# A change to a kernel

A Trainium2 kernel in raw Bass. Each change is traced through the code before it is run; then its result is given, and at the end why.

## The inputs

From the reference program:

~~~python
D_MODEL = 2048
BATCH = 1
SEQ = 512
DEPTH = 2
DEC_BATCH = 8
DEC_SEQ = 1
PAST_LEN = 4096
PAGE_SIZE = 128
HEAD_DIM = 128
H_HG = 4
H_ML = 6
H_RT = 6
W_HG = H_HG * HEAD_DIM
W_ML = H_ML * HEAD_DIM
W_RT = H_RT * HEAD_DIM
D_MIX = W_HG + W_ML + W_RT
CONV_W = 4
HG_CHUNK = 16
CHUNK = 64
ROPE_BASE = 10000.0
EPS = 1e-6
COL_SIZES = (W_HG, W_HG, W_HG,
             W_ML, W_ML, W_ML, H_ML, H_ML,
             W_RT, W_RT, W_RT,
             D_MIX)
N_IN = sum(COL_SIZES)
kernel_name = 'hymba_hgrn2_mlstm_retnet_step'
_drawn_inputs = setup_inputs
def setup_inputs(seed: int = 0) -> dict:
    key = jax.random.key(seed)
    ks = jax.random.split(key, 24)
    def nrm(k, shape, s):
        return s * jax.random.normal(k, shape, dtype=jnp.float32)
    return {
        'x_prompt': nrm(ks[0], (BATCH, SEQ, D_MODEL), 1.0),
        'x_sample': nrm(ks[1], (DEC_BATCH, DEC_SEQ, D_MODEL), 1.0),
        'state_hgrn': nrm(ks[2], (DEPTH, DEC_BATCH, H_HG, HEAD_DIM, HEAD_DIM), 0.5),
        'state_mlstm_C': nrm(ks[3], (DEPTH, DEC_BATCH, H_ML, HEAD_DIM, HEAD_DIM), 0.5),
        'state_mlstm_n': nrm(ks[4], (DEPTH, DEC_BATCH, H_ML, HEAD_DIM), 0.5),
        'state_mlstm_m': nrm(ks[5], (DEPTH, DEC_BATCH, H_ML), 1.0),
        'state_mlstm_conv': nrm(ks[6], (DEPTH, DEC_BATCH, CONV_W - 1, 2 * W_ML), 1.0),
        'state_ret': nrm(ks[7], (DEPTH, DEC_BATCH, H_RT, HEAD_DIM, HEAD_DIM), 0.5),
        'c_prompt': nrm(ks[8], (BATCH, D_MODEL), 1.0),
        'c_sample': nrm(ks[9], (DEC_BATCH, D_MODEL), 1.0),
        'g_norm': 1.0 + nrm(ks[10], (DEPTH, D_MODEL), 0.02),
        'w_ada': nrm(ks[11], (DEPTH, D_MODEL, 3 * D_MODEL), 0.5 * D_MODEL ** -0.5),
        'b_ada': nrm(ks[12], (DEPTH, 3 * D_MODEL), 0.02),
        'w_in': nrm(ks[13], (DEPTH, D_MODEL, N_IN), D_MODEL ** -0.5),
        'hgrn_lb': nrm(ks[14], (DEPTH, W_HG), 1.0),
        'mlstm_conv_w': nrm(ks[15], (DEPTH, CONV_W, 2 * W_ML), CONV_W ** -0.5),
        'mlstm_conv_b': nrm(ks[16], (DEPTH, 2 * W_ML), 0.02),
        'mlstm_b_i': nrm(ks[17], (DEPTH, H_ML), 0.1),
        'mlstm_b_f': jnp.linspace(3.0, 6.0, H_ML, dtype=jnp.float32)[None, :] + nrm(ks[18], (DEPTH, H_ML), 0.1),
        'mlstm_skip': 1.0 + nrm(ks[19], (DEPTH, W_ML), 0.02),
        'w_gn': 1.0 + nrm(ks[20], (DEPTH, D_MIX), 0.02),
        'w_out': nrm(ks[21], (DEPTH, D_MIX, D_MODEL), D_MIX ** -0.5),
        'g_final': 1.0 + nrm(ks[22], (D_MODEL,), 0.02),
    }
def setup_inputs(seed=0):
    import zlib
    import numpy as np
    out = dict(_drawn_inputs(seed))
    spreads = {}
    factors = {'mlstm_skip': 8.0, 'w_gn': 8.0, 'g_final': 2.826}
    for name, (base, spread) in spreads.items():
        noise = np.random.default_rng([zlib.crc32(name.encode()), seed]).standard_normal(out[name].shape)
        drawn = base * np.exp(spread * noise) if base else spread * noise
        out[name] = __import__('jax').numpy.asarray(drawn.astype(out[name].dtype))
    for name, factor in factors.items():
        out[name] = (out[name] * factor).astype(out[name].dtype)
    return out
~~~

## The kernel

This version passes the check below. Parts that the changes do not touch are left out, as marked.

~~~python
from contextlib import ExitStack
import numpy as np
import concourse.bass as bass
from concourse import mybir
F32 = mybir.dt.float32
F32R = mybir.dt.float32r
U8 = mybir.dt.uint8
ALU = mybir.AluOpType
ACT = mybir.ActivationFunctionType
P = 128
DEPTH, D, T, NS, HD = 2, 2048, 512, 8, 128
KB = D // P
TOK = T + NS
HALF = TOK // 2
QUART = TOK // 4
CH = 128
NC = T // CH
H_HG, H_ML, H_RT = 4, 6, 6
NH = H_HG + H_ML + H_RT
# ... lines 20 to 25 left out
CONV_W = 4
PAD = CONV_W - 1
# ... lines 28 to 30 left out
LEVELS = 7
# ... lines 32 to 61 left out
GR = 98
KINDS = ["rt"] + ["hg"] * H_HG + ["ml"] * H_ML + ["rt"] * (H_RT - 1)
FIRST_ML = KINDS.index("ml")
BASE = {"hg": 0, "ml": H_HG, "rt": H_HG + H_ML}
# ... lines 66 to 105 left out
def program(nc, x_cols, c_cols_d, prm_d, w_tiles, wo_tiles, w_gates, ada_first, conv_cols, st_hg, st_c, st_n, st_m, st_conv, st_rt,
# ... lines 107 to 109 left out
    with ExitStack() as ctx:
        def sb(name, *shape, dt=F32):
            return ctx.enter_context(nc.sbuf_tensor(name, list(shape), dt))
        def sem(name):
            return ctx.enter_context(nc.semaphore(name))
        pj = ctx.enter_context(nc.psum_tensor("pj", [P, 4, 512], F32))
        mx = ctx.enter_context(nc.psum_tensor("mx", [P, 4, 512], F32))
        cst = sb("cst", P, N_CST)
        lmask = sb("lmask", P, LEVELS * 128, dt=U8)
        with nc.sbuf_tensor("rows", [P, 2 * KB * TOK], F32) as rows_t:
# ... lines 120 to 126 left out
        xv = sb("xv", P, 2 * (PAD + TOK) + 3 * TOK)
        x0, x1 = xv[:, 0:PAD + TOK], xv[:, PAD + TOK:2 * (PAD + TOK)]
# ... lines 129 to 143 left out
        ss2 = sb("ss", P, 2, NS, HD)
        apart = sb("apart", P, 3, 4 * 32)
        big = lev[:, 4:6, :].rearrange("p a b -> p (a b)")
# ... lines 147 to 155 left out
        cvk = sb("cvk", P, 2, PAD + NS)
        sr = sb("sr", P, 3, HD)
        sw = sb("sw", P, HD)
        gcol = sb("gcol", P, H_ML, 4, NC)
        gsb = sb("gsb", P, H_ML, NS)
# ... lines 161 to 168 left out
        gate_at = (levf[:, LEVELS * T - 512:LEVELS * T], gate_b, rope_t[:, 0:512], rope_t[:, 512:1024])
# ... lines 170 to 180 left out
        gs = sb("gs", P, H_ML, 3)
        g8 = sb("g8", H_ML, 12, NS)
        g4 = sb("g4", H_ML, 4, NC)
# ... lines 184 to 189 stand in the diff
        ident = cst[:, C_ID:C_ID + 128]
        ones = cst[:, C_ONE:C_ONE + 128]
        pair = cst[0:GR, C_PAIR:C_PAIR + 2]
# ... lines 193 to 221 left out
        taken = sem("taken")
        out_added = sem("out_added")
        head_done = sem("head_done")
        ps = {n: sem("p_" + n) for n in ("score", "tr", "u", "o", "back", "ostr")}
        vs = {n: sem("v_" + n) for n in ("qk", "a", "chain", "ss", "ho", "blk", "lev", "pred",
                                         "conv_q", "conv_k", "ls", "lsz", "r", "qd", "osc", "nrow", "kw", "d1", "var")}
        as_ = {n: sem("a_" + n) for n in ("vt", "kt", "sr", "apart", "l1", "kk", "cvk",
                                          "dt", "lg", "silu", "lgz", "z", "rs")}
        gsem = {n: sem("g_" + n) for n in ("proj", "both", "rows", "a1", "v1", "a2", "tr", "col", "v2")}
# ... lines 231 to 236 stand in the diff
        half_done = sem("half_done")
        xrow = rows_t[:, 0:4 * D].rearrange("p (b d) -> p b d", b=4)
        half_h = KB * TOK // 2
        srow = rows_t[0:NS, 2 * half_h + D:2 * half_h + 2 * D]
        piece_at = [rows_t[:, kb * TOK:kb * TOK + D] for kb in range(0, 2 * KB, 4)] + [xv[:, 0:D], spare_t[:]]
# ... lines 242 to 253 left out
        def fin_rows(i):
            return slice(0, NS if FIN[i][0] == 4 else P)
        def fin_freed(e, i):
            e.wait_ge(fin_dve if i % 2 else fin_act, i // 2 + 1)
        def scorec(l, h, x):
            per = [LEVELS + 1 if k == "hg" else 1 for k in KINDS]
            return l * sum(per) + sum(per[:h]) + x
        def fold(m):
            if m == 0:
                return t3[:, 0:T]
            if m == LEVELS:
# ... lines 265 to 283 left out
        def gate_piece(j):
            whole = (ss2[:, 1].rearrange("p s v -> p (s v)"), ss2[:, 0].rearrange("p s v -> p (s v)"), None, xv[:, 0:2 * ADA_N],
                     levf[:, 0:2 * ADA_N], levf[:, 2 * ADA_N:4 * ADA_N], levf[:, 4 * ADA_N:6 * ADA_N],
                     xv[:, 2 * (PAD + TOK):2 * (PAD + TOK) + 2 * ADA_N])[j]
            if whole is None:
# ... lines 289 to 292 left out
        def head_of(l, h):
            kind = KINDS[h]
            i = KINDS[:h].count(kind)
            return kind, i, i + l * COUNT[kind], l * NH + h, l * TILES + 4 * h
        def same_parity(g):
            l, h = divmod(g, NH)
            return sum(KINDS[x % NH] == KINDS[h] and x % 2 == g % 2 for x in range(g + 1))
        def o_ready(e, l, kb):
            if kb < LOW_FIRST:
                e.wait_ge(o_lo_first, l * LOW_FIRST + kb + 1)
            else:
# ... lines 304 to 309 stand in the diff
        @block.sync
        def _(e):
            def load(t, par, src):
# ... lines 313 to 318 left out
            def first_tiles(l, tiles=(0, 1)):
                for j in tiles:
                    e.dma_start(raw[:, 2 * j:2 * j + 2, :].rearrange("p a b -> p (a b)"),
                                column_tile(l, COLS[KINDS[0]][j])).then_inc(raw_in[j], 16)
# ... lines 323 to 330 left out
            for j in range(4):
                ks = slice(j * KB // 4, (j + 1) * KB // 4)
# ... lines 333 to 336 left out
            for p in range(FIRST_PIECES):
                first_piece(p)
                if p == 11:
                    e.dma_start(levf[:, 0:LEVELS * 128], lm_d).then_inc(lm_in, 16)
                if p == 7:
                    load(2, 0, column_tile(0, COLS[KINDS[0]][2]))
            for l in range(DEPTH):
# ... lines 344 to 348 left out
                e.dma_start(m6[:], st_m[l].rearrange("b h -> h b"), allow_slow_non_contiguous=True).then_inc(gates_in, 16)
                e.dma_start(conv_old[l], st_conv[l, :, 1:PAD, :]).then_inc(stored, 16)
                state = {"hg": (st_hg, hg_s), "ml": (st_c, c_s), "rt": (st_rt, rt_s)}
                def fetch(h):
                    kind, i, n, g, _t = head_of(l, h)
                    e.wait_ge(stored, 16 * stores_before(g - 1 if h else g))
                    e.wait_ge(head_done, g)
                    e.dma_start(ss2[:, g % 2], state[kind][0][l, :, i].rearrange("b k v -> k b v")).then_inc(state_in[g % 2], 16)
                    if kind == "ml":
                        e.dma_start(cvc2[:, g % 2].rearrange("p j r -> p (j r)"), conv_cols[l, i]).then_inc(hist_in[g % 2], 16)
                        for s in range(2):
                            e.dma_start(nr2[s:GR:32, g % 2, :], st_n[l, s::2, i, :]).then_inc(nrow_in[g % 2], 16)
                    if kind == "rt" and g:
                        e.dma_start(hc2[:, g % 2, :], hc_d[i]).then_inc(hc_in[g % 2], 16)
                def store(h):
                    kind, i, n, g, _t = head_of(l, h)
                    if h == FIRST_ML:
                        e.dma_start(m_p[l].rearrange("b h -> h b"), g4[:, 3, NC - 1:NC],
                                    allow_slow_non_contiguous=True).then_inc(stored, 16)
                        e.dma_start(m_s[l].rearrange("b h -> h b"), g8[:, 3, :],
                                    allow_slow_non_contiguous=True).then_inc(stored, 16)
                    if kind == "ml":
                        e.wait_ge(as_["cvk"], n + 1)
                        e.dma_start(conv_new[l, i], cvk[:].rearrange("p j r -> p (j r)")).then_inc(stored, 16)
                    e.wait_ge(vs["ss"], g + 1)
                    e.dma_start(state[kind][1][l, :, i].rearrange("b k v -> k b v"), ss2[:, g % 2]).then_inc(stored, 16)
                    if kind == "ml":
                        e.wait_ge(vs["nrow"], n + 1)
                        for s in range(2):
                            e.dma_start(n_s[l, s::2, i, :], nr2[s:GR:32, g % 2, :]).then_inc(stored, 16)
                        e.dma_start(n_p[l, 0, i:i + 1].rearrange("h d -> d h"), st[:, NC - 1, HD:HD + 1],
                                    allow_slow_non_contiguous=True).then_inc(stored, 16)
# ... lines 381 to 389 left out
                for h in range(NH):
# ... lines 391 to 394 left out
                    if kind == "ml":
# ... lines 396 to 401 left out
                        e.dma_start(dt[:], rows_kept[l, i, :].partition_broadcast(P)).then_inc(rows_in, 16)
                        e.dma_start(iw, rows_kept[l, H_ML + i, :].partition_broadcast(P)).then_inc(rows_in, 16)
                    load(t + 3, 1, column_tile(l, COL_Z + slot * HD))
                    if h == 0:
                        if l == 0:
                            e.wait_ge(piece_used, FIRST_PIECES)
                            e.dma_start(hc2[:, 0, :], hc_d[0]).then_inc(hc_in[0], 16)
                            c0 = COLS[KINDS[1]][0]
# ... lines 410 to 415 left out
                    def gate_load(x):
# ... lines 417 to 419 left out
                        if session == 0:
                            e.wait_ge(head_done, l * NH + FIRST_ML + 1)
# ... lines 422 to 432 left out
                    if h == FIRST_ML + H_ML - 1:
                        e.wait_ge(gate_used, l * SESSIONS[0] + SESSIONS[l])
                        e.dma_start(rope_t, rope_d).then_inc(rope_in, 16)
# ... lines 436 to 441 stand in the diff
                            load(t + 4 + j, j, column_tile(l, c0))
                        else:
                            load(t + 4 + j, j, wo_tiles[l, j])
# ... lines 445 to 448 left out
                def y_load(n):
                    if n < 2:
                        e.wait_ge(vs["qk"], (l + 1) * NH)
                    elif n < 6:
                        e.wait_ge(head_done, (l + 1) * NH + 1)
# ... lines 454 to 464 left out
                def ada_loads(first, quarters):
                    if l:
                        return first
                    upto = min(2 * sum(ada_quarter(p) < quarters for p in range(ADA_PAIRS)) + ADA_SLOTS, 2 * ADA_PAIRS)
# ... lines 469 to 549 left out
        def _(e):
# ... lines 551 to 560 left out
            def tr(out, src, n):
                return e.transpose(out, src, cst[0:n, C_ID:C_ID + n])
# ... lines 563 to 574 left out
            for l in range(DEPTH):
# ... lines 576 to 594 left out
                def gate_session(h, x):
# ... lines 596 to 598 left out
                    e.wait_ge(head_done, l * NH + h + 1)
# ... lines 600 to 644 left out
                def tile_wait(t, j, g):
                    e.wait_ge(lo_done, t + 1)
                    e.wait_ge(taken, g * 4 + (j + 1))
# ... lines 648 to 673 left out
                def by_pass(t, par, hooks):
                    e.wait_ge(hi_done, t + 1)
                    e.wait_ge(taken, 3)
# ... lines 677 to 767 left out
                def gate_rows_project():
                    e.wait_ge(head_done, l * NH + 2)
# ... lines 770 to 777 left out
                def forget_rows():
# ... lines 779 to 782 left out
                    last.then_inc(gsem["rows"], 1)
                def gate_columns():
                    e.wait_ge(gsem["v2"], l + 1)
                    e.wait_ge(head_done, l * NH + FIRST_ML)
                    for what, rows in enumerate((g_u, g_src, g_floor)):
                        for c in range(NC):
                            tr(mx[:, 1, (what * NC + c) * 8:(what * NC + c) * 8 + H_ML], rows[:, c * CH:(c + 1) * CH], H_ML)
# ... lines 790 to 793 left out
                    e.matmul(mx[:, 3, 64:64 + H_ML * NS], cst[0:H_ML, C_ONE:C_ONE + 128], g_diag[:, 64:64 + H_ML * NS],
                             start=True, stop=True).then_inc(gsem["tr"], 1)
                def hooks_of(h):
                        kind, i, n, g, t = head_of(l, h)
# ... lines 798 to 804 stand in the diff
                        def v_rows():
                            e.wait_ge(taken, ht(g, 2))
                            for c in range(NC):
                                tr(mx[:, 1, c * HD:(c + 1) * HD], v[:, c * CH:(c + 1) * CH], P)
# ... lines 809 to 815 stand in the diff
                                e.wait_ge(vs["a"], g + 1)
                            else:
                                e.wait_ge(vs["qk"], g + 1)
# ... lines 819 to 826 stand in the diff
                                e.wait_ge(taken, ht(g, 2))
                            if kind == "ml":
                                e.wait_ge(as_["dt"], n + 1)
                                e.wait_ge(vs["qd"], n + 1)
                            for c in range(NC):
                                last = e.matmul(mx[:, 0, c * CH:(c + 1) * CH], k[:, c * CH:(c + 1) * CH],
                                                q[:, c * CH:(c + 1) * CH], start=True, stop=True)
                            last.then_inc(ps["score"], 1)
                        def level_scores(vs_range):
                            def run():
                                for lv in vs_range:
                                    if lv < 0:
                                        e.wait_ge(as_["kk"], n + 1)
                                        e.wait_ge(taken, ht(g, 1))
                                    else:
                                        e.wait_ge(vs["lev"], n * LEVELS + (lv + 1))
                                    if lv >= 3:
                                        e.wait_ge(vs["pred"], n * (LEVELS + 1) + (lv - 2))
                                    bank = (lv + 1) % 4
                                    for c in range(NC):
                                        for b in range(1 if lv + 1 == LEVELS else 2):
                                            s0 = c * CH + 64 * b
                                            t0_ = s0 + 64 if lv + 1 == LEVELS else s0
                                            key = k if lv < 0 else kdec(lv)
                                            query = x1[:, PAD + t0_:PAD + t0_ + 64] if lv < 0 else qd[:, t0_:t0_ + 64]
                                            last = e.matmul(mx[64 * b:64 * b + 64, bank, 64 * c:64 * c + 64],
                                                            key[:, s0:s0 + 64], query, start=True, stop=True)
                                    last.then_inc(ps["score"], 1)
# ... lines 855 to 871 stand in the diff
                            w = HD + 1 if kind == "ml" else HD
                            for c in range(NC):
                                out = mx[:, c, 0:w]
                                last = e.matmul(out, a[:, c, :], vt[:, c, 0:w], start=True, stop=(c == 0))
                                if c:
                                    last = e.matmul(out, qd[:, c * CH:(c + 1) * CH], st[:, c - 1, 0:w], start=False, stop=True)
                            if kind == "ml":
                                for j in range(4):
                                    r = slice(32 * j, 32 * j + 2)
                                    last = e.matmul(mx[:, j, 256:512], ones[r, :], q_pairs[r, :], start=True, stop=True)
                            else:
                                qs = x1[:, PAD + T:PAD + TOK] if kind == "hg" else q[:, T:TOK]
                                for j in range(4):
                                    last = e.matmul(mx[32 * j:32 * j + 2, 3, 256:512], qs[:, 2 * j:2 * j + 2],
                                                    ss[:, 2 * j:2 * j + 2, :].rearrange("p s v -> p (s v)"),
                                                    start=True, stop=True)
                            last.then_inc(ps["o"], 1)
                        def ml_os():
# ... lines 890 to 892 left out
                            last.then_inc(ps["ostr"], 1)
                        def back():
                            e.wait_ge(vs["ho"], g + 1)
                            for c in range(NC):
                                tr(mx[:, 2, c * CH:(c + 1) * CH], ho[:, c, :], P)
                            tr(mx[:, 3, 0:GR], hos[0:GR, :], GR).then_inc(ps["back"], 1)
                        if kind == "hg":
                            own = ({}, {2: (level_scores((-1, 0)),),
                                        **{lv + 2: (level_scores((lv,)),) for lv in range(1, 6)}},
                                   {0: (level_scores((6,)),), 2: (rows,), 4: (states_u,), 7: (outputs,)})
                            return own, {5: (back,)}
                        if kind == "ml" and session_of(h, 0) >= SESSIONS[l]:
                            return ({}, {}, {2: (scores, rows), 5: (states_u,)}), {0: (outputs,), 3: (ml_os,), 7: (back,)}
                        if kind == "ml":
# ... lines 907 to 913 stand in the diff
                    if h == 1:
                        own[0][4 if g == 1 else 1] = (gate_rows_project,)
                        own[0][7 if g == 1 else 4] = (forget_rows,)
# ... lines 917 to 934 left out
                def out_part(n, part):
                    if part == 0:
# ... lines 937 to 939 left out
                        else:
                            e.wait_ge(taken, (l + 1) * NH * 4 + n + 1)
# ... lines 942 to 1028 left out
        def _(e):
            def act(out, in_, func, **kw):
                return e.activation(out, in_, func, **kw)
            e.preload_act_table_set("natural_log_exp_and_others")
            e.drain().then_inc(taken, 2)
# ... lines 1034 to 1042 left out
            def high(t, half, par, used=True):
# ... lines 1044 to 1046 left out
                act(high_of(t), raw[:, 2 * par:2 * par + 2, :].rearrange("p a b -> p (a b)"), ACT.Copy).then_inc(hi_done, 1)
            def high_o(l, kb):
                act(hh[:, kb, :], o[:, kb, :], ACT.Copy).then_inc(o_hi, 1)
            def norm(n):
# ... lines 1051 to 1056 left out
                act(t3[:], t3[:], ACT.Exp, scale=-0.5).then_inc(rs_made, 1)
            def block_take(u):
# ... lines 1059 to 1062 left out
                act((qd, dt)[u % 2][:, 0:n], mx[:, 2 + u % 2, 0:n], ACT.Copy).then_inc(block_taken, 1)
            def ada_take(n, at, banks, before):
# ... lines 1065 to 1067 left out
                act(at[n % 2][:, 0:512], banks[:, n % 2, :], ACT.Copy).then_inc(ada_taken, 1)
            for l in range(DEPTH):
# ... lines 1070 to 1092 left out
                if l:
                    e.wait_ge(lb_diff, 1)
                    act(lbc[:, 2, :], lbc[:, 2, :], ACT.Exp, scale=-1.0)
# ... lines 1096 to 1099 left out
                def gate_logs():
# ... lines 1101 to 1106 left out
                    e.wait_ge(gsem["rows"], l + 1)
                    act(g_f.rearrange("p (b t) -> p b t", b=2), mx[0:H_ML, 1:3, 0:HALF], ACT.Copy)
# ... lines 1109 to 1111 left out
                    act(g_log, g_log, ACT.Exp, scale=-1.0)
                    e.drain()
                    act(g_log, g_log, ACT.Ln, bias=1.0).then_inc(gsem["a1"], 1)
                def gate_exps():
# ... lines 1116 to 1118 left out
                    act(g_floor[:, 0:T], g_floor[:, 0:T], ACT.Exp, scale=-1.0)
                    act(g4[:, 2, :], g4[:, 2, :], ACT.Exp)
                    act(g8[:, 0:2, :], g8[:, 4:6, :], ACT.Exp)
                    act(g8[:, 2, :], g8[:, 3, :], ACT.Exp, scale=-1.0).then_inc(gsem["a2"], 1)
# ... lines 1123 to 1129 stand in the diff
                            for b in range(2):
                                cs = slice(b * HALF, (b + 1) * HALF)
                                last = act(dst[:, off + b * HALF:off + (b + 1) * HALF], src[b][:, 0:HALF],
                                           ACT.Copy, scale=scale)
                                if swapped is not None:
# ... lines 1135 to 1140 stand in the diff
                                high(t0 + 3, (t0 + 3) // 2 + 1, 1)
# ... lines 1142 to 1160 stand in the diff
                                    last = act(kt[:, c, :], mx[:, 2, c * HD:(c + 1) * HD], ACT.Copy, scale=gcol[:, i, 1, c:c + 1])
                            else:
# ... lines 1163 to 1168 stand in the diff
                            act(dst, dst, ACT.Exp, scale=-1.0)
                            e.drain()
                            return act(dst, dst, ACT.Ln, bias=1.0)
                        def silu(dst, src, name, count):
                            e.wait_ge(vs[name], n + 1)
                            log1p_exp(dst, src).then_inc(as_["lg"], 1)
                            e.wait_ge(vs["ls"], count)
                            act(dst, dst, ACT.Exp).then_inc(as_["silu"], 1)
                        if kind == "rt":
                            if g:
                                take(0, x0, PAD, swapped=t3)
# ... lines 1180 to 1186 stand in the diff
                            take(0, x0, PAD)
                            e.wait_ge(vs["r"], n + 1)
                            act(dt[:], dt[:], ACT.Exp).then_inc(as_["dt"], 1)
                            silu(t3[:], t1[:], "conv_q", 2 * n + 1)
                            take(1, x1, PAD)
                            silu(t4[:], t2[:], "conv_k", 2 * n + 2)
                            e.wait_ge(stored, 16 * stores_before(g))
                            act(cvk[:], xv[:, 0:2 * (PAD + TOK)].rearrange("p (j t) -> p j t", j=2)[:, :, T:T + PAD + NS],
                                ACT.Copy).then_inc(as_["cvk"], 1)
                            take(2, v, 0)
                            rows("ml")
                        else:
                            take(0, x0, PAD)
                            f = x0[:, PAD:PAD + TOK]
                            e.drain()
                            log1p_exp(t1[:], f).then_inc(as_["l1"], 1)
                            e.wait_ge(vs["d1"], n + 1)
                            act(t3[:], t2[:], ACT.Exp)
                            if g:
                                e.wait_ge(ps["back"], g)
                            act(k[:], t4[:], ACT.Exp, bias=lbc[:, 1, i:i + 1]).then_inc(as_["kk"], 1)
                            if h == 1:
                                gate_logs()
# ... lines 1210 to 1216 stand in the diff
                            for kb in range(12):
                                e.wait_ge(z_quarter, 3 * l + kb // 4 + 1)
                                high_o(l, kb)
                        take(3, z, 0)
                        e.drain()
                        log1p_exp(zw[:], z[:]).then_inc(as_["lgz"], 1)
# ... lines 1223 to 1228 left out
                        act(rstd[:], rstd[:], ACT.Exp, scale=-0.5).then_inc(as_["rs"], 1)
                        e.wait_ge(vs["lsz"], g + 1)
                        act(zw[:], zw[:], ACT.Exp).then_inc(as_["z"], 1)
                for h in range(NH):
                    head(h)
                e.wait_ge(head_done, (l + 1) * NH + 1)
# ... lines 1235 to 1243 left out
            for half in range(2):
# ... lines 1245 to 1252 left out
                for i in range(FIN_EARLY * half, len(FIN) if half else FIN_EARLY, 2):
                    b, r = FIN[i][0], fin_rows(i)
                    e.wait_ge(fin_t, i + 1)
                    act(fin_out(i), fin_bank(i)[r], ACT.Copy, scale=sm[r, b:b + 1]).then_inc(fin_act, 1)
        @block.vector
        def _(e):
            def tt(out, a_, b_, op):
                return e.tensor_tensor(out, a_, b_, op)
# ... lines 1261 to 1264 left out
            def bc(ap, axis, n):
                return ap.unsqueeze(axis).broadcast_to([*ap.shape[:axis], n, *ap.shape[axis:]])
# ... lines 1267 to 1282 left out
            e.sem_inc(head_done, 1)
# ... lines 1284 to 1302 left out
            for l in range(DEPTH):
# ... lines 1304 to 1331 left out
                for part, (first, count) in enumerate(FIRST_BLOCKS if l == 0 else ((0, 8), (8, 8))):
# ... lines 1333 to 1373 left out
                    if l == 0 and part == 1:
                        e.wait_ge(lm_in, 16)
                        ts(lmask[:], levf[:, 0:LEVELS * 128], 0.5, None, ALU.is_gt).then_inc(lm_taken, 1)
# ... lines 1377 to 1432 left out
                def gate_copies():
                    e.wait_ge(gsem["tr"], l + 1)
# ... lines 1435 to 1455 left out
                for h in range(NH):
# ... lines 1457 to 1461 left out
                        ss, hc, nr = ss2[:, g % 2], hc2[:, g % 2], nr2[:, g % 2]
# ... lines 1463 to 1466 left out
                        def blocks(src, dst):
                            tt(dst.rearrange("p (s d) -> p s d", s=2), bc(src, 1, 2), bc(pair, 2, HD), M)
                        def rope(j, dst, nth):
                            e.wait_ge(taken, ht(g, nth))
# ... lines 1471 to 1489 left out
                        if kind == "rt":
# ... lines 1491 to 1499 left out
                            e.drain().then_inc(vs["qk"], 1)
                            gate_sums(h)
                            e.wait_ge(ps["score"], scorec(l, h, 1))
# ... lines 1503 to 1505 left out
                        elif kind == "ml":
# ... lines 1507 to 1514 left out
                            e.wait_ge(taken, ht(g, 0))
                            e.wait_ge(hist_in[g % 2], 16 * same_parity(g))
                            conv(0, t1, "conv_q")
                            e.wait_ge(as_["lg"], 2 * n + 1)
                            log_sigmoid(t3[:], t1[:], "ls")
                            e.wait_ge(as_["silu"], 2 * n + 1)
                            tt(q[:], t1[:], t3[:], M)
                            e.wait_ge(taken, ht(g, 1))
# ... lines 1523 to 1525 left out
                            e.wait_ge(as_["lg"], 2 * n + 2)
                            log_sigmoid(t4[:], t2[:], "ls")
                            e.wait_ge(as_["silu"], 2 * n + 2)
                            stt(k[:], t2[:], SCALE, t4[:], M, M)
                            e.drain().then_inc(vs["qk"], 1)
                            gate_sums(h)
                            e.wait_ge(ps["score"], scorec(l, h, 1))
                            tt(t1[:, 0:T], mx[:, 0, :], dt[:], M)
                            e.drain().then_inc(vs["a"], 1)
                        else:
# ... lines 1536 to 1547 left out
                            e.wait_ge(as_["l1"], n + 1)
# ... lines 1549 to 1553 left out
                            e.wait_ge(as_["kk"], n + 1)
# ... lines 1555 to 1564 left out
                            e.wait_ge(taken, ht(g, 1))
                            tt(qd[:], x1[:, PAD:PAD + T], t3[:, 0:T], M)
                            e.drain().then_inc(vs["lev"], 1)
                            e.sem_inc(vs["qk"], 1)
                            for lv in range(LEVELS):
                                e.wait_ge(ps["score"], scorec(l, h, lv + 2))
                                q_step(lv + 1)
                                e.drain().then_inc(vs["lev"] if lv + 1 < LEVELS else vs["kw"], 1)
                                for x in (-1, 0) if lv == 0 else (lv,):
                                    bank = mx[:, (x + 1) % 4, 0:256].rearrange("p (c t) -> p c t", c=NC)
                                    for b in range(1 if x + 1 == LEVELS else 2):
                                        r = slice(64 * b, 64 * b + 64)
                                        if x < 0:
                                            tt(a[r, :, r], bank[r], bc(ident[r, r], 1, NC), M)
                                        elif x + 1 == LEVELS:
                                            e.tensor_copy(a[0:64, :, 64:128], bank[r])
                                        else:
                                            mk = lmask[r, 128 * x + 64 * b:128 * x + 64 * b + 64]
                                            e.copy_predicated(a[r, :, r], bc(mk, 1, NC), bank[r])
# ... lines 1584 to 1588 left out
                        if h == 3:
                            gate_diagonals()
                        def low_first(kbs):
# ... lines 1592 to 1605 stand in the diff
                            blocks(sr[0:GR, 0, :], q_pairs[0:GR, :])
# ... lines 1607 to 1612 stand in the diff
                        for c in range(NC):
                            uc = mx[:, c, 0:w]
                            if c == 0:
                                e.tensor_copy(st[:, 0, 0:w], uc)
                            else:
                                stt(st[:, c, 0:w], st[:, c - 1, 0:w], chunk_decay[:, c:c + 1], uc, M, A_)
# ... lines 1619 to 1625 stand in the diff
                            ts(kn, sr[0:GR, 1, :], gs[0:GR, i, 1:2], None, M)
                            e.drain()
                            e.wait_ge(nrow_in[g % 2], 32 * same_parity(g))
                            stt(nr[0:GR], nr[0:GR], gs[0:GR, i, 0:1], kn, M, A_)
                            e.drain().then_inc(vs["nrow"], 1)
                            e.tensor_tensor_reduce(out=t3[0:GR, 0:HD], in0=nr[0:GR], in1=sr[0:GR, 0, :], scale=1.0, scalar=0.0,
                                                   op0=M, op1=A_, accum_out=sm[0:GR, 63:64])
# ... lines 1633 to 1635 left out
                        e.wait_ge(ps["o"], g + 1)
                        if kind == "ml":
                            den, den2 = sm[:, 34:38], sm[:, 20:24]
                            tt(big.rearrange("p (j n) -> p j n", j=4), ss4, mx[:, 0:4, 256:512], M)
# ... lines 1640 to 1642 left out
                            e.reduce_sum(sm[:, 40:48], big.rearrange("p (s d) -> p s d", s=NS), axis=mybir.AxisListType.X)
# ... lines 1644 to 1646 left out
                            absolute(sm[0:GR, 63:64], sm[0:GR, 63:64])
                            e.drain()
                            e.reciprocal(den, den)
                            tt(sm[0:GR, 63:64], sm[0:GR, 63:64], gs[0:GR, i, 2:3], MAX)
                            e.drain()
                            tt(den2, den, den, M)
                            e.reciprocal(sm[0:GR, 63:64], sm[0:GR, 63:64])
                            e.drain()
                            e.wait_ge(ps["ostr"], n + 1)
# ... lines 1656 to 1683 left out
                        e.wait_ge(as_["lgz"], g + 1)
                        log_sigmoid(zw[:], z[:], "lsz")
                        e.wait_ge(as_["rs"], g + 1)
# ... lines 1687 to 1697 left out
                        e.wait_ge(as_["z"], g + 1)
                        tt(z[:], z[:], zw[:], M)
                        e.drain()
                        e.wait_ge(ps["back"], g + 1)
                        if h == 0:
                            e.wait_ge(y_saved, (l + 1) * 16)
                        dst = o[:, BASE[kind] + i, :]
# ... lines 1705 to 1717 left out
                        e.drain().then_inc(head_done, 1)
# ... lines 1719 to 1792 left out
        for which in (1, 0):
# ... lines 1794 to 1835 left out
~~~

## The check

Each version is built for the chip and then run in the instruction-level simulator with its race detector on. The run must end, and the outputs must be finite and agree with the reference within bounds. A version can fail by a data race, a semaphore race, a deadlock, NaN or inf, wrong values, a read of memory that it has not written, or a refusal by the build. The simulator fills memory that was never written with NaN and refuses most reads of bytes that still belong to an earlier tile.

## Change 1, to the kernel above

~~~diff
--- before.py
+++ after.py
@@ -184,6 +184,7 @@
         m6 = sb("m6", H_ML, NS)
         hos = sw
         y_kept = nc.dram_tensor("y_kept", [DEPTH, P, KB * TOK], F32, kind="Internal").ap()
+        v_kept = nc.dram_tensor("v_kept", [NS, HD], F32, kind="Internal").ap()
         rows_kept = nc.dram_tensor("rows_kept", [DEPTH, 2 * H_ML, T], F32, kind="Internal").ap()
         def y_tile(n):
             return (x0, x1)[n][:, 0:TOK] if n < 2 else (t1, t2, t3, t4)[n % 4][:]
@@ -231,6 +232,7 @@
         stored, rope_in = sem("stored"), sem("rope_in")
         hist_in = [sem(f"hist_in{j}") for j in range(2)]
         state_in, nrow_in, hc_in = ([sem(f"{n}{j}") for j in range(2)] for n in ("state_in", "nrow_in", "hc_in"))
+        v_saved, v_in = sem("v_saved"), sem("v_in")
         fin_n, fin_t, out_st = sem("fin_n"), sem("fin_t"), sem("out_st")
         fin_acc, fin_sum, fin_rs = sem("fin_acc"), sem("fin_sum"), sem("fin_rs")
         fin_act, fin_dve = sem("fin_act"), sem("fin_dve")
@@ -304,6 +306,8 @@
                 e.wait_ge(o_lo, l * (KB - LOW_FIRST) + kb - LOW_FIRST + 1)
         def high_of(t):
             return whi_third if t % TILES == 2 else whi[:, t % 2, :]
+        def plain_before(g):
+            return sum(KINDS[x % NH] != "ml" for x in range(g))
         def ht(g, j):
             return g * 4 + j + 3
         block = ctx.enter_context(nc.Block())
@@ -436,6 +440,11 @@
                     for j in range(2):
                         if (l, h, j) == (0, 0, 0):
                             continue
+                        if j == 1 and kind != "ml":
+                            e.wait_ge(v_saved, 16 * (plain_before(g) + 1))
+                            e.wait_ge(head_done, g + 1)
+                            e.wait_ge(ps["score"], scorec(l, h, LEVELS + 1 if kind == "hg" else 1))
+                            e.dma_start(big, v_kept.rearrange("s d -> (s d)").partition_broadcast(P)).then_inc(v_in, 16)
                         if h + 1 < NH:
                             nk, ni = KINDS[h + 1], KINDS[:h + 1].count(KINDS[h + 1])
                             c0 = COLS[nk][j] + ni * HD
@@ -798,7 +807,7 @@
                         ss, hc = ss2[:, g % 2], hc2[:, g % 2]
                         def sample_rows():
                             e.wait_ge(vs["qk"], g + 1)
-                            e.wait_ge(as_["apart"], g + 1)
+                            e.wait_ge(as_["apart"], n + 1)
                             for j, at in enumerate((1, 2, 0)):
                                 last = tr(mx[0:GR, 3, j * HD:(j + 1) * HD], apart[:, at, 0:GR], P)
                             return last
@@ -809,7 +818,8 @@
                         def k_rows():
                             kw = kdec(LEVELS) if kind == "hg" else k
                             for c in range(NC):
-                                tr(mx[:, 2, c * HD:(c + 1) * HD], kw[:, c * CH:(c + 1) * CH], P)
+                                last = tr(mx[:, 2, c * HD:(c + 1) * HD], kw[:, c * CH:(c + 1) * CH], P)
+                            return last
                         def rows():
                             if kind == "hg":
                                 e.wait_ge(vs["kw"], n + 1)
@@ -819,8 +829,10 @@
                                 if h >= FIRST_ML:
                                     e.wait_ge(gate_added, l * SESSIONS[0] + min(session_of(h, 3), SESSIONS[l]))
                             v_rows()
-                            k_rows()
-                            sample_rows().then_inc(ps["tr"], 1)
+                            last = k_rows()
+                            if kind == "ml":
+                                last = sample_rows()
+                            last.then_inc(ps["tr"], 1)
                         def scores():
                             e.wait_ge(vs["qk"], g + 1)
                             if h == 0:
@@ -855,17 +867,18 @@
                             return run
                         def states_u():
                             e.wait_ge(vs["a"], g + 1)
-                            e.wait_ge(vs["blk"], g + 1)
                             e.wait_ge(as_["vt"], g + 1)
                             e.wait_ge(as_["kt"], g + 1)
-                            e.wait_ge(as_["sr"], g + 1)
+                            if kind == "ml":
+                                e.wait_ge(vs["blk"], n + 1)
+                                e.wait_ge(as_["sr"], n + 1)
                             w = HD + 1 if kind == "ml" else HD
                             for c in range(NC):
                                 last = e.matmul(mx[:, c, 0:w], kt[:, c, :], vt[:, c, 0:w], start=True, stop=True)
-                            lhs = sw if kind == "ml" else sr[:, 1, :]
-                            for j in range(4):
-                                r = slice(32 * j, 32 * j + 2)
-                                last = e.matmul(mx[:, j, 256:512], lhs[r, :], big[r, 0:256], start=True, stop=True)
+                            if kind == "ml":
+                                for j in range(4):
+                                    r = slice(32 * j, 32 * j + 2)
+                                    last = e.matmul(mx[:, j, 256:512], sw[r, :], big[r, 0:256], start=True, stop=True)
                             last.then_inc(ps["u"], 1)
                         def outputs():
                             e.wait_ge(vs["ss"], g + 1)
@@ -907,7 +920,7 @@
                             return ({}, {}, {1: (scores, rows), 4: (states_u,), 7: (outputs,)}), {3: (ml_os,), 7: (back,)}
                         if g == 0:
                             return ({}, {}, {(2, 1): (scores, rows)}), {2: (states_u,), 4: (outputs,), 8: (back,)}
-                        return ({}, {}, {1: (scores, rows), 4: (states_u,), 7: (outputs,)}), {5: (back,)}
+                        return ({}, {}, {1: (scores, rows), 3: (states_u,), 7: (outputs,)}), {5: (back,)}
                 for h in range(NH):
                     kind, i, n, g, t = head_of(l, h)
                     own, late = hooks_of(h)
@@ -1123,7 +1136,7 @@
                 def head(h):
                         kind, i, n, g, t0 = head_of(l, h)
                         hc = hc2[:, g % 2]
-                        def take(j, dst, off, scale=1.0, swapped=None):
+                        def take(j, dst, off, scale=1.0, swapped=None, kept=None):
                             t = t0 + j
                             src = (mx[:, 0], mx[:, 1]) if (h, j) == (0, 2) else (pj[:, 2 * (j % 2)], pj[:, 2 * (j % 2) + 1])
                             e.wait_ge(tile_done, t + 1)
@@ -1135,6 +1148,8 @@
                                     act(swapped[0:64, cs], src[b][64:128, 0:HALF], ACT.Copy, scale=scale)
                                     last = act(swapped[64:128, cs], src[b][0:64, 0:HALF], ACT.Copy, scale=scale)
                             last.then_inc(taken, 1)
+                            if kept is not None:
+                                kept()
                             if h or j > 1:
                                 high(t + 2, (t + 2) // 2 + 1, j % 2)
                             elif j == (0 if l else 1):
@@ -1142,19 +1157,16 @@
                         def by_four(ap):
                             return ap.rearrange("p m (j x) -> p m j x", x=ap.shape[2] // 4)[:, :, :, 0:2]
                         def rows(scaled):
-                            if g:
-                                e.wait_ge(ps["tr"], g)
-                            e.wait_ge(taken, ht(g, 2))
-                            vqk = xv[:, 2 * (PAD + TOK):2 * (PAD + TOK) + 3 * TOK].rearrange("p (m t) -> p m t", m=3)[:, :, T:TOK]
-                            if scaled == "hg":
-                                act(by_four(apart[:, 1:2, :]), by_four(x1[:, PAD + T:PAD + TOK].unsqueeze(1)), ACT.Copy)
-                                last = act(by_four(apart[:, 0:3:2, :]), by_four(vqk[:, 0:3:2, :]), ACT.Copy)
+                            if scaled == "ml":
+                                e.wait_ge(taken, ht(g, 2))
+                                vqk = xv[:, 2 * (PAD + TOK):2 * (PAD + TOK) + 3 * TOK].rearrange("p (m t) -> p m t", m=3)[:, :, T:TOK]
+                                e.wait_ge(vs["qk"], g + 1)
+                                act(by_four(apart[:]), by_four(vqk), ACT.Copy).then_inc(as_["apart"], 1)
+                            e.wait_ge(ps["tr"], g + 1)
+                            if scaled == "ml":
+                                act(sr[0:GR], mx[0:GR, 3, 0:3 * HD].rearrange("p (j d) -> p j d", j=3), ACT.Copy).then_inc(as_["sr"], 1)
                             else:
-                                e.wait_ge(vs["qk"], g + 1)
-                                last = act(by_four(apart[:]), by_four(vqk), ACT.Copy)
-                            last.then_inc(as_["apart"], 1)
-                            e.wait_ge(ps["tr"], g + 1)
-                            act(sr[0:GR], mx[0:GR, 3, 0:3 * HD].rearrange("p (j d) -> p j d", j=3), ACT.Copy).then_inc(as_["sr"], 1)
+                                e.wait_ge(v_saved, 16 * (plain_before(g) + 1))
                             act(vt[:, :, 0:HD], mx[:, 1, :].rearrange("p (c d) -> p c d", c=NC), ACT.Copy).then_inc(as_["vt"], 1)
                             if scaled == "ml":
                                 for c in range(NC):
@@ -1163,6 +1175,11 @@
                                 last = act(kt, mx[:, 2, :].rearrange("p (c d) -> p c d", c=NC), ACT.Copy,
                                            scale=hc[:, HC_ST:HC_ST + 1] if scaled == "rt" else 1.0)
                             last.then_inc(as_["kt"], 1)
+                        def keep_v():
+                            e.wait_ge(taken, ht(g, 2))
+                            e.wait_ge(v_in, 16 * plain_before(g))
+                            e.dma_start(v_kept.rearrange("s d -> d s"), v[:, T:TOK],
+                                        allow_slow_non_contiguous=True).then_inc(v_saved, 16)
                         def log1p_exp(dst, src):
                             act(dst, src, ACT.Abs)
                             e.drain()
@@ -1180,7 +1197,7 @@
                             take(1, x1, PAD, SCALE, swapped=t4)
                             if g == 0:
                                 take(0, x0, PAD, swapped=t3)
-                            take(2, v, 0)
+                            take(2, v, 0, kept=keep_v)
                             e.wait_ge(hc_in[g % 2], 16 * same_parity(g))
                             rows("rt")
                         elif kind == "ml":
@@ -1210,7 +1227,7 @@
                             if h == 3:
                                 gate_exps()
                             take(1, x1, PAD, SCALE)
-                            take(2, v, 0)
+                            take(2, v, 0, kept=keep_v)
                             rows("hg")
                         e.wait_ge(head_done, g + 1)
                         if h + 1 == NH:
@@ -1592,14 +1609,12 @@
                             for kb in kbs:
                                 e.wait_ge(o_hi, l * KB + kb + 1)
                                 tt(hl[:, kb, :], o[:, kb, :], hh[:, kb, :].bitcast(F32), S_).then_inc(o_lo_first, 1)
-                        e.wait_ge(as_["sr"], g + 1)
                         if kind == "ml":
+                            e.wait_ge(as_["sr"], n + 1)
                             ts(sw[0:GR], sr[0:GR, 2, :], gs[0:GR, i, 1:2], None, M)
                             e.memset(vt[:, :, HD:HD + 1], 1.0)
                             blocks(sr[0:GR, 1, :], big[0:GR, 0:256])
-                        else:
-                            blocks(sr[0:GR, 2, :], big[0:GR, 0:256])
-                        e.drain().then_inc(vs["blk"], 1)
+                            e.drain().then_inc(vs["blk"], 1)
                         e.wait_ge(state_in[g % 2], (g // 2 + 1) * 16)
                         tt(ss, ss, bc(token_decay, 2, HD), M)
                         if kind == "ml":
@@ -1607,6 +1622,15 @@
                         e.drain()
                         if h + 1 == NH:
                             low_first(range(LOW_FIRST // 2))
+                        def outer():
+                            e.wait_ge(v_in, 16 * (plain_before(g) + 1))
+                            vb = big.rearrange("p (s d) -> p s d", s=NS)
+                            tt(vb, vb, bc(k[:, T:TOK], 2, HD), M)
+                            e.drain()
+                            tt(ss, ss, vb, A_)
+                            e.drain()
+                        if kind == "hg":
+                            outer()
                         e.wait_ge(ps["u"], g + 1)
                         e.wait_ge(stored, 16 * stores_before(g))
                         w = HD + 1 if kind == "ml" else HD
@@ -1619,7 +1643,10 @@
                             e.drain()
                         e.drain().then_inc(vs["chain"], 1)
                         ss4 = ss.rearrange("p (j s) v -> p j (s v)", s=2)
-                        tt(ss4, ss4, mx[:, 0:4, 256:512], A_)
+                        if kind == "ml":
+                            tt(ss4, ss4, mx[:, 0:4, 256:512], A_)
+                        elif kind == "rt":
+                            outer()
                         e.drain().then_inc(vs["ss"], 1)
                         if kind == "ml":
                             kn = t3[0:GR, HD:2 * HD]
~~~

### Trace

1. The diff, hunk by hunk.
 - New DRAM tensor `v_kept` [8,128] and semaphores `v_saved`, `v_in`.
 - New counter `plain_before(g)`, the non-ml heads before g.
 - Sync, at j == 1 of plain heads: three waits, then a broadcast DMA of `v_kept` into `big` (`lev[:, 4:6]`, 1024 columns).
 - PE: `apart` is counted by n. `k_rows` returns its last transpose, and `sample_rows` is ml only. `states_u` writes columns 256:512 for ml only and waits on `blk` and `sr` by n. The rt hook moves from 4 to 3.
 - ACT: `take` gains `kept`, and `keep_v` issues the store of `v[:, T:TOK]`. `rows` copies `apart` and `sr` for ml only; plain heads wait on `v_saved`.
 - DVE: `sr` and `blk` work is ml only. `outer()` forms k times v in `big` and adds it to `ss`, before the chain for hg and after it for rt.

2. Do the recounted semaphores match? `apart`, `sr` and `blk` are now incremented once per ml head. With n = i + l*6, the first ml head waits for 1, the last of layer 0 for 6 and the last of layer 1 for 12. The printed waits all use n + 1. `ps["tr"]`, `vt`, `kt` and `ps["u"]` still rise once per head, because `last.then_inc(ps["tr"], 1)` stands on either branch. These counts agree.

3. Is the value of `taken` right in `keep_v`? ACT starts with `taken` at 2, so three takes in head 0 give 5, and `ht(0,2)` = 0+2+3 = 5. For g = 7 the value is 33 = 28+5. For g = 31, a plain head, it is 129 = 124+5. Head 0 takes tiles 1, 0, 2, which changes no total. The DMA therefore reads v after both half copies have completed.

4. Can `v_kept` or v be overwritten early? Plain heads run g = 0..4, then 11..15, 16..20 and 27..31. `plain_before` is 0 at g=0, 4 at 4, 5 at 11, 10 at 16 and 19 at 31. The store at g waits `v_in >= 16*plain_before(g)`, so every earlier broadcast has landed. At g=0 that is zero. The load waits for `16*(plain_before(g)+1)`, at most 320. Only one DMA per semaphore is in flight, so the partial-increment mixture that the Trainium skill's DMA page warns of does not arise. The next `take(2, v, ...)` is on ACT after `e.wait_ge(v_saved, ...)` in `rows`, which protects v.

5. Does the broadcast meet older uses of `big`? `head_done` is preset to 1, so `head_done >= g+1` means heads 0..g-1 are finished, their DVE use of `big` included. In an ml head PE reads `big` in `states_u`, and DVE passes `ps["u"]` before that head ends. An hg head also uses lev for decayed keys. `scorec(l,h,8)` covers all eight increments, levels -1 to 6, so PE has read every level key. For rt one increment suffices, since its `scores` raises `ps["score"]` only once.

6. One DVE action remains beside that load: at lv = 6 `q_step(7)` runs after the same eighth score. Does it read or write `lev[:, 4:6]`? The bodies of `q_step`, `kdec` and `fold` are left out. After that wait the printed code reads only `mx`, `ident` and `lmask`. No printed access collides; this is a residual risk.

7. Can the waits close a circle? Sync at j=1 in head g needs `keep_v` from ACT, the preceding head done, and scores from PE. ACT reaches `take(2)` after tiles 0 and 1. PE scores sit in the pass on tile t+3 or earlier, whose load `load(t + 3, 1, ...)` is issued before the j loop. The j=0 load of t+4 also precedes, so `high(t+4)` after `take(2)` has its bytes. Of the tile loads issued in this head's pass of the loop, only t+5, for the following head, stands behind the new DMA. `keep_v` depends on previous plain heads alone. For g=0 the state hook is late, in the pass on tile 4, loaded separately at h=0. No cycle appears in the printed lines; the placement of `store(h)` is left out.

8. Does `rows` still run on PE with its operands? The rt hook runs `scores`, which waits on `qk`, before `rows`. The hg branch waits on `kw`. `v_rows` waits for `taken`. Moving `states_u` from 4 to 3 leaves its waits on `a`, `vt` and `kt`, none dependent on later PE work. Thus the dropped `qk` wait in `sample_rows` leaves no uncovered operand.

9. PSUM: with the `sr` copy gone for plain heads, does anything read bank 3 while `states_u` writes it? The hg level 6 in bank 3 is read by DVE before `vs["a"]`, on which `states_u` waits. Banks 1 and 2 are read by ACT under `vt` and `kt`. DVE reads the chain before `vs["ss"]`, and `outputs` waits on it. Columns 256:512 go unread for plain heads until `outputs` writes bank 3 with `start=True`.

10. Are the numbers the same? Formerly `sr[:,1]` held k (`at` = 2 of v, q, k) and `big` held v in blocks, giving the product of k and v per sample. Now `bc(k[:, T:TOK], 2, HD)` is [128,8,128] and `vb` is v of sample s across partitions. `v_kept` is written as `s d -> d s`, with d on partitions, and read flat in s,d order: element s*128+d. The product is added to decayed `ss` [k,s,v], the same result.

11. Same-engine order on DVE: `tt(ss, ss, token_decay)` is followed by a drain before `outer`, and inside it drains separate product, sum and the following increment. For rt the chain's drain also precedes. k in hg was made visible through `as_["kk"]`; ACT rewrites k only after `ps["back"]` of that head, past `ho`.

12. Operands: DMAs touch SBUF and DRAM only. The store takes 4-byte runs, 8 for each of 128 partitions, far below the 65,535 descriptor limit on the Trainium skill's DMA page, with the slow flag passed. The broadcast has 128 partitions outermost and repeats only its source. `outer` uses SBUF operands starting at partition 0.

13. Removed waits: ACT lost `ps["tr"] >= g`, but the preceding head already passed `ps["tr"] >= (g-1)+1`. The lost DVE wait on `sr` in plain heads guarded only the deleted `blocks`. `sr` is rewritten by ACT after `head_done` for earlier heads.

14. The riskiest new access is the broadcast into `big` during an hg head. It is closed against PE by `scorec(l, h, LEVELS + 1 ...)` and against DVE's reader by `v_in`; the hidden part of `q_step(7)` could still race. Nothing printed fails, so a pass is forecast, with a data race as the main alternative.

Verdict before the run: it passes the check (chance of passing: 68 in 100).

### Result

The version passed the check. It also gave the right result on a Trainium2 chip.

## Why change 1 passed

A near version failed with a data race:

~~~text
RaceCondition: Single-core race (core 0)
READ(xv) without proper synchronization with prior op WRITE(xv) which is DVE instruction #536, but this READ is only synchronized with DVE instructions through #534.
Prior Instruction I-25139 : DVE Memset out=[dt.float32@xv_set+1174:[[2606, 128], [129, 4]]] mode=Const constant=1065353216 
Current Instruction I-5795 :  PE Matmult wait:S[a_kt]>=6 out=[dt.float32@mx_set:[[2048, 128], [1, 129]]] in=[dt.float32@xv_set+1046:[[2606, 128], [1, 129]], dt.float32@t2_set:[[520, 128], [1, 128]]] start_tensor_calc=True stop_tensor_calc=True tile_size=(128, 128) tile_position=(0, 0) 
~~~

From that version to this one:

~~~diff
--- before.py
+++ after.py
@@ -870,10 +870,11 @@
                             e.wait_ge(as_["vt"], g + 1)
                             e.wait_ge(as_["kt"], g + 1)
+                            if kind == "ml":
+                                e.wait_ge(vs["blk"], n + 1)
+                                e.wait_ge(as_["sr"], n + 1)
                             w = HD + 1 if kind == "ml" else HD
                             for c in range(NC):
                                 last = e.matmul(mx[:, c, 0:w], kt[:, c, :], vt[:, c, 0:w], start=True, stop=True)
                             if kind == "ml":
-                                e.wait_ge(vs["blk"], n + 1)
-                                e.wait_ge(as_["sr"], n + 1)
                                 for j in range(4):
                                     r = slice(32 * j, 32 * j + 2)
~~~

The weakest point is column `HD` of `vt`. The matmuls in `states_u` read `vt[:, c, 0:w]` with w = 129 in an ml head, but only 128 of those columns come from ACT, whose copy into `vt[:, :, 0:HD]` raises `as_["vt"]`. The ones column comes from DVE, `e.memset(vt[:, :, HD:HD + 1], 1.0)`, and its only completion signal before that read is `e.drain().then_inc(vs["blk"], 1)`. Here `e.wait_ge(vs["blk"], n + 1)` stands ahead of the first matmul, as the unconditional `blk` wait did before the change.

The near version made the same wait only before the `sw`/`big` matmuls. Its message names this pair: the memset writes xv at 1174 with step 129, and the matmul reads 129 elements from 1046, so its last is 1174. `S[a_kt]>=6` is g = 5, the first ml head (n = 0). The PE read was synchronized with DVE only through #534; the memset is #536.

The rule behind the message: a read by another engine needs a wait on an increment that shows the write complete. The Trainium skill's architecture page agrees: the engines run in parallel and synchronize only through semaphores. Plain heads have w = 128, never read the column and no longer run the `big` matmuls in `states_u`, so they can omit `blk`. The near version on a chip: not run.

The trace in hindsight. The forecast was right, but the line that mattered was never examined. Step 2 checked only the counts of `blk`, and step 8 listed `a`, `vt` and `kt` for `states_u` without asking who writes column `HD`; no step followed the memset to the first matmul. The recounts in steps 3 and 4 hold: 5, 33, 129, and at most 320.

Step 5's "PE has read every level key" covers levels -1 to 6 only; `k_rows` reads `kdec(LEVELS)` later. Steps 5 and 6 rest on the left-out `kdec` and `q_step`, and step 7 on the left-out pass order. The passing run reported no race on the `big` load and no deadlock, so those doubts are settled for the simulator.

To carry over. When a wait is made conditional or moved within a block, list every write its semaphore covers, including a single column filled by another engine, and check that the wait still precedes the first instruction reading any of them.
